# Hybrid block: SSD and differential attention, product-key experts, gated per-layer embedding

A Trainium2 kernel in raw Bass, and a series of changes to it. Each change is traced through the code, then its result is given.

The kernel runs five phases in turn: `mixer`, `retrieval`, `scoring`, `values` and `embedding`, all but `scoring` working on `h`, which holds 512 tokens as four tiles of 128 partitions. Each phase opens its own SBUF and PSUM tensors, allocates its own semaphores and writes one instruction stream per engine inside `nc.Block()`. In `mixer`, `retrieval` and `embedding`, `Banks` hands PSUM banks out in the order of a tile list: TensorE raises `pe_tile` once per tile, and a bank is taken again only after the semaphore named for its last reader. `Line` counts an engine's own increments so that the engine can wait for its own earlier results. At the end of a phase `new_sem.free()` clears the phase's semaphores and runs a barrier over all engines.

## The inputs

The reference program's inputs, by name, type and shape:

~~~text
x: float32 [1, 512, 1024]
p: float32 [1, 1, 512, 256]
positions: int32 [1, 512]
norm_mix_g: float32 [1, 1024]
w_in: float32 [1, 1024, 3080]
conv_w: float32 [1, 4, 1024]
conv_b: float32 [1, 1024]
dt_bias: float32 [1, 8]
a_log: float32 [1, 8]
d_skip: float32 [1, 8]
ssd_norm_g: float32 [1, 512]
q_norm_g: float32 [1, 64]
k_norm_g: float32 [1, 64]
lam_vecs: float32 [1, 4, 64]
diff_norm_g: float32 [1, 128]
w_out: float32 [1, 1024, 1024]
norm_ffn_g: float32 [1, 1024]
peer_wq: float32 [1, 1024, 2048]
peer_k1: float32 [1, 128, 128]
peer_k2: float32 [1, 128, 128]
peer_u: float32 [1, 16384, 1024]
peer_v: float32 [1, 16384, 1024]
ple_proj: float32 [1, 256, 1024]
ple_norm_g: float32 [1, 1024]
ple_gate_norm_g: float32 [1, 1024]
ple_gate_w: float32 [1, 1024, 1024]
~~~

## The kernel

This version passes the check below. Parts that the changes do not touch are left out, as marked.

~~~python
import math
from contextlib import ExitStack
import numpy as np
import concourse.bass as bass
from concourse import mybir
F32 = mybir.dt.float32
F32R = mybir.dt.float32r
I32 = mybir.dt.int32
U32 = mybir.dt.uint32
ALU = mybir.AluOpType
ACT = mybir.ActivationFunctionType
AX = mybir.AxisListType
P = 128
T = 512
D = 1024
TB = T // P
DC = D // P
HD = 64
SSD_H, SSD_G, SSD_N, SSD_W = 8, 2, 128, 512
HPG = SSD_H // SSD_G
TAPS = 4
DIFF_H = 4
CHUNK = 64
XBC_C = 1024 // P
PH, NK, TOPK = 8, 128, 16
LISTS = 2 * PH
PAIRS = PH * TOPK
ROW_LEN = [TOPK // (i + 1) for i in range(TOPK)]
CAND = sum(ROW_LEN)
LONG_ROWS = sum(n > 1 for n in ROW_LEN)
PLE = 256
EPS = 1e-6
LAM_INIT = 0.2
NEG = -1e30
LOWEST = -3.0e38
MAGIC = 12582912.0
# ... lines 37 to 40 left out
K_ID, K_TRI, K_NEG, K_IOTA, K_URO, K_NRO, K_INV = 0, 128, 256, 384, 512, 640, 704
K_END = 736
R_DTB, R_ALOG, R_DSK, R_QG, R_KG, R_LAM, R_DG, R_SG = 0, 8, 16, 24, 88, 152, 408, 536
R_END = 1048
C_MIX, C_FFN, C_GATE, C_CW, C_CB = 0, 8, 16, 24, 56
C_END = 64
UR = 4
GT = 32
STEP_TOK = 8
LOOP_A = 64
GRP = 4
class Line:
    def __init__(self, eng, sem):
        self.eng, self.sem, self.count, self.last = eng, sem, {}, None
    def did(self, ins, sem=None):
        sem = sem or self.sem
        n = self.count[id(sem)] = self.count.get(id(sem), 0) + 1
        ins.then_inc(sem, 1)
        self.last = (sem, n)
    def settle(self):
        self.eng.wait_ge(*self.last)
def col(ap, i):
    return ap[:, i:i + 1]
def spread_last(ap, n):
    return ap.unsqueeze(len(ap.shape)).to_broadcast([*ap.shape, n])
class Semaphores:
    def __init__(self, nc):
        self.nc, self.all = nc, []
    def __call__(self, name):
        self.all.append(self.nc.alloc_semaphore(name))
        return self.all[-1]
    def free(self):
        self.nc.clear_and_free_semaphores(self.all)
        self.nc.all_engine_barrier()
def mixer_tiles():
    out = []
    out += [(("xT", c), "nT_ready", c + 1) for c in range(DC)]
    out += [(("xbc", c), "conv_done", c + 1) for c in range(XBC_C)]
    out += [(("dt", 0), "dtraw_done", 1)]
    out += [(("q", t), "qk_roped", t + 1) for t in range(TB)]
    out += [(("k", t), "qk_roped", TB + t + 1) for t in range(TB)]
    out += [(("v", t), "v_ready", t + 1) for t in range(TB)]
    out += [(("z", t), "z_ready", t + 1) for t in range(TB)]
    out += [(("qkT", i), "qkT_ready", i + 1) for i in range(2 * DIFF_H)]
    for t in range(TB):
        out += [(("xsT", t), "xs_ready", t + 1), (("bT", t), "btok_ready", t + 1)]
    for t in range(TB):
        out += [(("cs", t), "ncs_ready", t + 1)]
        out += [(("csb", t, g), "decay_ready", 2 * t + g + 1) for g in range(SSD_G)]
        out += [(("cb", t), "m_ready", 2 * t + 2)]
        out += [(("y", t), "y_ready", t + 1)]
        if t:
            out += [(("yo", t), "y_ready", t + 1)]
        if t < TB - 1:
            out += [(("st", t), "state_ready", t + 1)]
    units = TB * DIFF_H
    for i in range(units + 2):
        if i < units:
            out += [(("s", i, c), "probs_ready", 2 * i + c + 1) for c in range(2)]
        if 0 <= i - 1 < units:
            out += [(("aT", i - 1), "attnT_ready", i)]
        if 0 <= i - 2:
            out += [(("o", i - 2), "o_ready", i - 1)]
    out += [(("yT", c), "yT_ready", c + 1) for c in range(DC)]
    out += [(("h", i), "h_ready", i + 1) for i in range(2 * TB)]
    return out
class Banks:
    def __init__(self, psum, tiles, sems, done):
        self.psum, self.sems, self.done = psum, sems, done
        self.index = {name: n for n, (name, _, _) in enumerate(tiles)}
        self.frees = [(s, v) for _, s, v in tiles]
        self.n = psum.shape[1]
    def at(self, *name):
        return self.psum[:, self.index[name] % self.n, :]
    def take(self, pe, *name):
        i = self.index[name] - self.n
        if i >= 0:
            s, v = self.frees[i]
            pe.wait_ge(self.sems[s], v)
        return self.at(*name)
    def filled(self, eng, *name):
        eng.wait_ge(self.done, self.index[name] + 1)
        return self.at(*name)
def mixer(nc, shared, io):
    h = shared["h"]
    con, cols = shared["con"], shared["cols"]
    NW, NRING = 8, 2
    new_sem = Semaphores(nc)
    with ExitStack() as ctx:
        sb = lambda n, s, d=F32: ctx.enter_context(nc.sbuf_tensor(n, s, d))
        names = ["nT_ready", "conv_done", "dtraw_done", "qk_roped", "v_ready", "z_ready", "qkT_ready", "xs_ready",
                 "btok_ready", "ncs_ready", "decay_ready", "m_ready", "y_ready", "state_ready", "probs_ready",
                 "attnT_ready", "o_ready", "yT_ready", "h_ready", "const_loaded", "x_loaded", "dtw_loaded", "pe_tile", "act_line",
                 "dve_line", "sumsq_ready", "ms_ready", "root_ready", "xn_ready", "sine_asked", "sine_ready",
                 "qksq_ready", "qkms_ready", "qkroot_ready", "qk_ready", "xbc_ready", "abs_ready", "edt_ready",
                 "dt_asked", "lam_asked", "lam_exp", "xdt_ready", "ecs_ready", "attn_ready", "bias_ready",
                 "fin_sq", "fin_ms", "fin_root", "mix_ready", "aexp_ready", "alog_go"]
        sem = {n: new_sem("m_" + n) for n in names}
        w_loaded = [new_sem(f"m_w_loaded{i}") for i in range(NRING)]
        psum = ctx.enter_context(nc.psum_tensor("m_psum", [P, 8, 512], F32))
        bank = Banks(psum, mixer_tiles(), sem, sem["pe_tile"])
        wring = sb("m_w", [P, NRING, DC, 512])
        wdt = sb("m_wdt", [P, DC, SSD_H])
        rows = sb("m_rows", [P, R_END])
        nT = sb("m_nT", [P, DC, T])
        mix = sb("m_mix", [P, TB, D])
        xbcT = sb("m_xbcT", [P, XBC_C, T])
        zs = sb("m_zs", [P, TB, SSD_W])
# ... lines 149 to 151 left out
        btok = sb("m_btok", [P, TB, SSD_G * SSD_N])
        tab = sb("m_tab", [P, 4, TB, 2, HD // 2])
        ang = sb("m_ang", [P, 5, TB, HD // 2])
        posf = sb("m_posf", [P, TB])
        posi = sb("m_posi", [P, TB], I32)
# ... lines 157 to 178 left out
        X_DT, X_NA, X_DA, X_NCS, X_ECS, X_A, X_B, X_C = range(8)
# ... lines 180 to 186 left out
        def _(sp):
# ... lines 188 to 191 left out
            sp.dma_start(rows[:, :], io["rows"]).then_inc(sem["const_loaded"], 16)
            sp.dma_start(posi[:, :], io["positions"]).then_inc(sem["const_loaded"], 16)
            sp.dma_start(wdt[:, :, :], io["w_dt"].rearrange("p (c n) -> p c n", c=DC)).then_inc(sem["dtw_loaded"], 16)
            last = [("xbc", 3), ("xbc", 7), ("q", TB - 1), ("k", TB - 1), ("v", TB - 1), ("z", TB - 1)]
            for n in range(NW):
                if n >= NRING:
                    sp.wait_ge(sem["pe_tile"], bank.index[last[n - NRING]] + 1)
                src = io["w_in"][n] if n < 6 else io["w_out"][n - 6]
                sp.dma_start(wring[:, n % NRING, :, :], src.rearrange("p (c n) -> p c n", c=DC)).then_inc(w_loaded[n % NRING], 16)
        @block.tensor
        def _(pe):
            def tile_done(ins):
                ins.then_inc(sem["pe_tile"], 1)
            def weights(n):
                pe.wait_ge(w_loaded[n % NRING], 16 * (n // NRING + 1))
                return wring[:, n % NRING, :, :]
            pe.wait_ge(sem["const_loaded"], 64)
# ... lines 209 to 328 left out
        def _(act):
# ... lines 330 to 342 left out
            for i in range(2 * TB):
                src = bank.filled(act, "qk"[i // TB], i % TB)
                if i:
                    act.wait_ge(sem["qkms_ready"], i)
                me.did(act.activation(sqj[:, :], src, ACT.Square), sem["qksq_ready"])
                act.wait_ge(sem["qkms_ready"], i + 1)
                me.did(act.activation(qks[:, 1, i, :], qks[:, 0, i, :], ACT.Sqrt), sem["qkroot_ready"])
            for t in range(TB):
# ... lines 351 to 414 left out
        def _(dve):
            me = Line(dve, sem["dve_line"])
            def step(ins, s=None):
                me.did(ins, s)
                me.settle()
# ... lines 420 to 446 left out
            for j in range(2):
                a0 = R_LAM + 128 * j
                me.did(dve.tensor_tensor_reduce(ropeA[:, 0, 64 * j:64 * j + 64], rows[:, a0:a0 + 64], rows[:, a0 + 64:a0 + 128], 1.0, 0.0,
                                                ALU.mult, ALU.add, col(lam, j)), None if j == 0 else sem["lam_asked"])
            me.settle()
            for c in range(XBC_C):
                src = bank.filled(dve, "xbc", c)
                tap = lambda k: col(cols, C_CW + TAPS * c + k)
                step(dve.tensor_scalar(xbcT[:, c, :], src, tap(3), col(cols, C_CB + c), ALU.mult, ALU.add))
                for k in (2, 1, 0):
                    s = 3 - k
                    step(dve.scalar_tensor_tensor(xbcT[:, c, s:T], src[:, 0:T - s], tap(k), xbcT[:, c, s:T], ALU.mult, ALU.add),
                         sem["conv_done"] if k == 0 else None)
            DT = lambda i: dts[:, i, :, :]
            src = bank.filled(dve, "dt", 0)
            bias = rows[:, R_DTB:R_DTB + 8].unsqueeze(1).to_broadcast([P, TB, 8])
            step(dve.tensor_tensor(DT(X_DT), src[:, 0:32].rearrange("p (t n) -> p t n", t=TB), bias, ALU.add), sem["dtraw_done"])
            step(dve.scalar_tensor_tensor(DT(X_A), DT(X_DT), -1.0, DT(X_DT), ALU.mult, ALU.max), sem["abs_ready"])
            for i in range(2 * TB):
                w, t = i // TB, i % TB
                src = bank.filled(dve, "qk"[w], t)
                dve.wait_ge(sem["qksq_ready"], i + 1)
                me.did(dve.tensor_reduce(qks[:, 2, i, :], sqj[:, :].rearrange("p (h d) -> p h d", d=HD), AX.X, ALU.add))
                me.settle()
                me.did(dve.tensor_scalar(qks[:, 0, i, :], qks[:, 2, i, :], 1.0 / HD, EPS, ALU.mult, ALU.add), sem["qkms_ready"])
                q4 = src.rearrange("p (h two r) -> p h two r", two=2, r=32)
                a4 = ropeA[:, i % 2, :].rearrange("p (h two r) -> p h two r", two=2, r=32)
                b4 = ropeB[:, i % 2, :].rearrange("p (h two r) -> p h two r", two=2, r=32)
                cosg = tab[:, 2 * w, t, :, :].unsqueeze(1).to_broadcast([P, 8, 2, 32])
                me.did(dve.tensor_tensor(a4, q4, cosg, ALU.mult))
                for half in range(2):
                    sing = tab[:, 2 * w + 1, t, half, :].unsqueeze(1).to_broadcast([P, 8, 32])
                    me.did(dve.tensor_tensor(b4[:, :, half, :], q4[:, :, 1 - half, :], sing, ALU.mult))
                me.settle()
                step(dve.tensor_tensor(ropeA[:, i % 2, :], ropeA[:, i % 2, :], ropeB[:, i % 2, :], ALU.add), sem["qk_roped"])
                dve.wait_ge(sem["qkroot_ready"], i + 1)
                step(dve.reciprocal(qks[:, 3, i, :], qks[:, 1, i, :]))
                step(dve.tensor_tensor(qn[:, t, w, :].rearrange("p (h d) -> p h d", d=HD), ropeA[:, i % 2, :].rearrange("p (h d) -> p h d", d=HD),
                                       spread_last(qks[:, 3, i, :], HD), ALU.mult), sem["qk_ready"])
            dve.wait_ge(sem["edt_ready"], 1)
            step(dve.tensor_scalar(DT(X_A), DT(X_B), 2.0, None, ALU.add))
            step(dve.reciprocal(DT(X_C), DT(X_A)))
            step(dve.tensor_tensor(DT(X_A), DT(X_B), DT(X_C), ALU.mult))
# ... lines 490 to 501 left out
            step(dve.tensor_scalar(lam[:, 5:6], lam[:, 4:5], LAM_INIT, None, ALU.subtract))
            h8 = lambda ap: ap.rearrange("p (h d) -> p h d", d=HD)
            for t in range(TB):
                src = bank.filled(dve, "cs", t)
                step(dve.tensor_scalar(dts[:, X_NCS, t, :], src[:, 0:SSD_H], -1.0, None, ALU.mult), sem["ncs_ready"])
                dve.wait_ge(sem["xs_ready"], t + 1)
                if t:
                    dve.wait_ge(sem["pe_tile"], bank.index[("st", t - 1)] + 1)
                step(dve.tensor_tensor(h8(xdt[:, :]), h8(xs[:, t, :]), spread_last(dts[:, X_DT, t, :], HD), ALU.mult), sem["xdt_ready"])
                dve.wait_ge(sem["decay_ready"], 2 * t + 2)
                dl = spread_last(dec[:, :, :, :].rearrange("p g r l -> p (g r) l")[:, :, P - 1], HD)
# ... lines 513 to 556 left out
            for b in range(TB):
                dve.wait_ge(sem["o_ready"], DIFF_H * (b + 1))
                for hh in range(DIFF_H):
                    o = qn[:, b, 0, hh * P:(hh + 1) * P]
                    me.did(dve.tensor_tensor_reduce(ropeA[:, b % 2, hh * P:(hh + 1) * P], o, o, 1.0, 0.0, ALU.mult, ALU.add,
                                                    col(ssq, 8 + 4 * b + hh)))
                me.settle()
            me.did(dve.tensor_scalar(msq[:, 0:8], ssq[:, 0:8], SSD_G / SSD_W, EPS, ALU.mult, ALU.add))
            step(dve.tensor_scalar(msq[:, 8:24], ssq[:, 8:24], 1.0 / P, EPS, ALU.mult, ALU.add), sem["fin_ms"])
            dve.wait_ge(sem["fin_root"], 1)
            step(dve.reciprocal(rstdq[:, 0:24], rootq[:, 0:24]))
# ... lines 568 to 573 left out
                for hh in range(DIFF_H):
                    me.did(dve.scalar_tensor_tensor(mix[:, t, SSD_W + hh * P:SSD_W + (hh + 1) * P], qn[:, t, 0, hh * P:(hh + 1) * P],
                                                    col(rstdq, 8 + 4 * t + hh), rows[:, R_DG:R_DG + P], ALU.mult, ALU.mult),
                           sem["mix_ready"] if hh == DIFF_H - 1 else None)
            for half in range(2):
                for t in range(TB):
                    src = bank.filled(dve, "h", half * TB + t)
                    hv = h[:, t, half * 512:(half + 1) * 512]
                    me.did(dve.tensor_tensor(hv, hv, src, ALU.add), sem["h_ready"])
    new_sem.free()
def retrieval(nc, shared, io):
    h, con, cols, hn_hi, hn_lo, scores = (shared[k] for k in ("h", "con", "cols", "hn_hi", "hn_lo", "scores"))
    new_sem = Semaphores(nc)
    with ExitStack() as ctx:
        sb = lambda n, s, d=F32: ctx.enter_context(nc.sbuf_tensor(n, s, d))
        names = ["sumsq_ready", "ms_ready", "root_ready", "xn_ready", "nT_ready", "lo_ready", "qT_ready", "scores_ready",
                 "k_loaded", "pe_tile", "act_line", "dve_line"]
        sem = {n: new_sem("r_" + n) for n in names}
        w_loaded = [new_sem(f"r_w_loaded{i}") for i in range(4)]
        psum = ctx.enter_context(nc.psum_tensor("r_psum", [P, 8, 512], F32))
        tiles = [(("nT", c), "nT_ready", 2 * (c + 1)) for c in range(DC)]
        tiles += [(("q", f), "qT_ready", f + 1) for f in range(LISTS)]
        tiles += [(("s", i), "scores_ready", i + 1) for i in range(TB * LISTS // 4)]
        bank = Banks(psum, tiles, sem, sem["pe_tile"])
        w = sb("r_w", [P, 4, DC, 512])
        keys = sb("r_keys", [P, 2, NK])
        qx = sb("r_qx", [P, LISTS, T])
        nT = sb("r_nT", [P, DC, T])
        small = sb("r_small", [P, 16])
        ss, ms, root, rstd = (small[:, 4 * i:4 * i + 4] for i in range(4))
        ident = con[:, K_ID:K_ID + P]
        xn = lambda t: qx[:, 2 * t:2 * t + 2, :].rearrange("p a n -> p (a n)")
        block = ctx.enter_context(nc.Block())
        @block.sync
        def _(sp):
            sp.dma_start(keys[:, :, :], io["keys"].rearrange("p (a k) -> p a k", a=2)).then_inc(sem["k_loaded"], 16)
            for n in range(4):
                sp.dma_start(w[:, n, :, :], io["w_q"][n].rearrange("p (c n) -> p c n", c=DC)).then_inc(w_loaded[n], 16)
        @block.tensor
        def _(pe):
# ... lines 614 to 619 left out
            pe.wait_ge(sem["nT_ready"], 2 * DC)
            for f in range(LISTS):
                if f % 4 == 0:
                    pe.wait_ge(w_loaded[f // 4], 16)
                out = bank.take(pe, "q", f)
                for d in range(DC):
                    last = pe.matmul(out, w[:, f // 4, d, (f % 4) * P:(f % 4 + 1) * P], nT[:, d, :], start=(d == 0), stop=(d == DC - 1))
                last.then_inc(sem["pe_tile"], 1)
            pe.wait_ge(sem["k_loaded"], 16)
            pe.wait_ge(sem["qT_ready"], LISTS)
            for i in range(TB * LISTS // 4):
                t, f0 = i // 4, (i % 4) * 4
# ... lines 632 to 636 left out
        def _(act):
# ... lines 638 to 642 left out
            for c in range(DC):
                src = bank.filled(act, "nT", c)
                me.did(act.activation(nT[:, c, :], src, ACT.Copy, scale=col(cols, C_FFN + c)), sem["nT_ready"])
                me.did(act.activation(hn_hi[:, c, :], src, ACT.Copy, scale=col(cols, C_FFN + c)), sem["nT_ready"])
            for f in range(LISTS):
                src = bank.filled(act, "q", f)
                me.did(act.copy(qx[:, f, :], src), sem["qT_ready"])
        @block.vector
        def _(dve):
            me = Line(dve, sem["dve_line"])
            dve.wait_ge(sem["sumsq_ready"], TB)
            me.did(dve.tensor_scalar(ms, ss, 1.0 / D, EPS, ALU.mult, ALU.add), sem["ms_ready"])
            dve.wait_ge(sem["root_ready"], 1)
            me.did(dve.reciprocal(rstd, root))
            me.settle()
            for t in range(TB):
                me.did(dve.tensor_scalar(xn(t), h[:, t, :], col(rstd, t), None, ALU.mult), sem["xn_ready"])
            for c in range(DC):
                dve.wait_ge(sem["nT_ready"], 2 * c + 2)
                me.did(dve.tensor_tensor(hn_lo[:, c, :], nT[:, c, :], hn_hi[:, c, :].bitcast(F32), ALU.subtract), sem["lo_ready"])
            for i in range(TB * LISTS // 4):
                src = bank.filled(dve, "s", i)
                me.did(dve.tensor_copy(scores[:, i // 4, (i % 4) * 4:(i % 4) * 4 + 4, :], src.rearrange("p (l k) -> p l k", k=NK)),
                       sem["scores_ready"])
    new_sem.free()
def scoring(nc, shared, io, act_dram, gate_dram):
    con, hn_hi, hn_lo, scores = (shared[k] for k in ("con", "hn_hi", "hn_lo", "scores"))
    WAITS = 23
    OPS = 1 + 5 * LISTS + 2 + 2 * (LONG_ROWS + 1) + 5 * PH + 2 + 6 + 4 + WAITS
    n_steps = NK
    new_sem = Semaphores(nc)
    with ExitStack() as ctx:
        sb = lambda n, s, d=F32: ctx.enter_context(nc.sbuf_tensor(n, s, d))
        S = lambda n: new_sem("s_" + n)
        ring = lambda n, k: [S(f"{n}{i}") for i in range(k)]
        u_loaded, hi_ready, lo_ready, u_scored, act_ready, act_stored = (
            ring(n, UR) for n in ("u_loaded", "hi_ready", "lo_ready", "u_scored", "act_ready", "act_stored"))
        spread_ready, gates_summed, gates_copied = (ring(n, 2) for n in ("spread_ready", "gates_summed", "gates_copied"))
        tile_stored = ring("tile_stored", 2)
        dve_line, act_line = S("dve_line"), S("act_line")
        exp_ready, found_ready, turned, turned_copied = (
            S(n) for n in ("exp_ready", "found_ready", "turned", "turned_copied"))
        psU = ctx.enter_context(nc.psum_tensor("s_psU", [P, UR, T], F32))
        psG = ctx.enter_context(nc.psum_tensor("s_psG", [P, 2, 2, 4, P], F32))
# ... lines 687 to 696 left out
        at = 0
        for name, n in (("s_cur", LISTS * NK), ("best", LISTS * TOPK), ("bestf", LISTS * TOPK), ("cand", 2 * PH * CAND), ("cid", PH * CAND)):
            cut[name] = work[:, 1, at:at + n]
            at += n
        assert at <= NK * GT and 4 * TOPK * CAND <= NK * GT
        s_cur = cut["s_cur"].rearrange("p (l k) -> p l k", l=LISTS)
        best, bestf = (cut[n].rearrange("p (l k) -> p l k", l=LISTS) for n in ("best", "bestf"))
        cand = cut["cand"].rearrange("p (a h c) -> p a h c", a=2, h=PH)
        cid = cut["cid"].rearrange("p (h c) -> p h c", h=PH)
        hold = sb("s_hold", [P, 1])
        besti = sb("s_besti", [P, LISTS, TOPK], U32)
        top = sb("s_top", [P, PH, TOPK])
        pos = sb("s_pos", [P, PH, TOPK], U32)
        posf = sb("s_posf", [P, PH, TOPK])
        idi = sb("s_idi", [P, 3, PAIRS], I32)
        found = sb("s_found", [P, TB, 3, PAIRS])
        zsum = sb("s_zsum", [P, 2, TB * PH])
        ident, iota = con[:, K_ID:K_ID + P], con[:, K_IOTA:K_IOTA + P]
        block = ctx.enter_context(nc.Block())
        @block.sync
        def _(sp):
            def load(step, s):
                sp.dma_start(u_raw[:, s, :], io["u_t"][step]).then_inc(u_loaded[s], 16)
# ... lines 720 to 733 left out
        def _(pool):
            with pool.Fori(0, n_steps // UR) as it:
                for s in range(UR):
                    pool.wait_ge(hi_ready[s], it + 1)
                    pool.wait_ge(u_scored[s], it)
                    pool.tensor_tensor(u_lo[:, s, :], u_raw[:, s, :], u_hi[:, s, :].bitcast(F32), ALU.subtract).then_inc(lo_ready[s], 1)
        @block.tensor
        def _(pe):
            def score(it, s):
                pe.wait_ge(lo_ready[s], it + 1)
                pe.wait_ge(act_ready[s], it)
                for n, (uu, hh) in enumerate(((u_hi, hn_hi), (u_hi, hn_lo), (u_lo, hn_hi))):
                    for d in range(DC):
                        last = pe.matmul(psU[:, s, :], uu[:, s, d * P:(d + 1) * P], hh[:, d, :],
                                         start=(n == 0 and d == 0), stop=(n == 2 and d == DC - 1))
                last.then_inc(u_scored[s], 1)
# ... lines 750 to 768 left out
        def _(act):
            def split(it, s):
                act.wait_ge(u_loaded[s], 16 * it + 16)
                act.wait_ge(u_scored[s], it)
                act.wait_ge(lo_ready[s], it)
                act.copy(u_hi[:, s, :], u_raw[:, s, :]).then_inc(hi_ready[s], 1)
            def gelu(it, s):
                act.wait_ge(u_scored[s], it + 1)
                act.wait_ge(act_stored[s], 16 * it)
                act.activation(acts[:, s, :], psU[:, s, :], ACT.Gelu).then_inc(act_ready[s], 1)
            split(0, 0)
            split(0, 1)
            with act.Fori(0, LOOP_A // UR) as it:
                for s in range(UR):
                    split(it + (s + 2) // UR, (s + 2) % UR)
                    gelu(it, s)
            act.wait_ge(dve_line, TB * OPS)
            act.activation(found[:, :, 2, :], found[:, :, 2, :], ACT.Exp).then_inc(exp_ready, 1)
            last = n_steps - LOOP_A
# ... lines 788 to 807 left out
            for tile in range(2):
                act.wait_ge(tile_stored[tile], 16 * n_it)
        @block.vector
        def _(dve):
            def retrieve(t):
                me = Line(dve, dve_line)
                did = me.did
                def wait():
                    dve.wait_ge(dve_line, me.count[id(dve_line)] + t * OPS)
                    did(dve.memset(hold[:, :], 0.0))
                did(dve.tensor_copy(s_cur[:, :, :], scores[:, t, :, :]))
                wait()
                for l in range(LISTS):
                    did(dve.max(best[:, l, 0:8], s_cur[:, l, :]))
                wait()
                for l in range(LISTS):
                    did(dve.max_index(besti[:, l, 0:8], best[:, l, 0:8], s_cur[:, l, :]))
                wait()
                for l in range(LISTS):
                    did(dve.match_replace(s_cur[:, l, :], best[:, l, 0:8], s_cur[:, l, :], LOWEST))
                wait()
                for l in range(LISTS):
                    did(dve.max(best[:, l, 8:16], s_cur[:, l, :]))
                wait()
                for l in range(LISTS):
                    did(dve.max_index(besti[:, l, 8:16], best[:, l, 8:16], s_cur[:, l, :]))
                wait()
# ... lines 835 to 840 left out
                for out, src in ((cand[:, 0, :, :], b4), (cid, i4)):
                    at = 0
                    for i in range(LONG_ROWS):
                        n = ROW_LEN[i]
                        did(dve.tensor_tensor(out[:, :, at:at + n], src[:, :, 1, 0:n], src[:, :, 0, i:i + 1].to_broadcast([P, PH, n]), ALU.add))
                        at += n
                    did(dve.tensor_tensor(out[:, :, at:CAND], src[:, :, 0, LONG_ROWS:TOPK],
                                          src[:, :, 1, 0:1].to_broadcast([P, PH, TOPK - LONG_ROWS]), ALU.add))
                wait()
# ... lines 850 to 884 left out
            with dve.Fori(0, TB) as t:
                retrieve(t)
            done = TB * OPS
            def step(ins):
                nonlocal done
                ins.then_inc(dve_line, 1)
                done += 1
                dve.wait_ge(dve_line, done)
            dve.wait_ge(exp_ready, 1)
            e3 = found[:, :, 2, :].rearrange("p t (h k) -> p t h k", h=PH)
            z2 = zsum[:, :, :].rearrange("p a (t h) -> p a t h", t=TB)
            step(dve.tensor_reduce(z2[:, 0, :, :], e3, AX.X, ALU.add))
            step(dve.reciprocal(zsum[:, 1, :], zsum[:, 0, :]))
            dve.tensor_tensor(e3, e3, spread_last(z2[:, 1, :, :], TOPK), ALU.mult).then_inc(found_ready, 1)
# ... lines 899 to 904 left out
            with dve.Fori(0, (n_steps - LOOP_A) // 8) as j:
                for k in range(8):
                    par = k % 2
                    tok = lambda a: spread_last(pair[:, a, bass.ds(j * (8 * STEP_TOK) + k * STEP_TOK, STEP_TOK)], P)
                    dve.wait_ge(gates_summed[par], 4 * j + k // 2)
                    first = dve.tensor_tensor(onehot[:, par, 0, :, :], iota3, tok(0), ALU.is_equal)
                    first.then_inc(dve_line, 1)
                    dve.wait_ge(dve_line, 16 * j + (done + 2 * k + 1))
                    dve.tensor_tensor(onehot[:, par, 0, :, :], onehot[:, par, 0, :, :], tok(2), ALU.mult).then_inc(dve_line, 1)
                    dve.tensor_tensor(onehot[:, par, 1, :, :], iota3, tok(1), ALU.is_equal).then_inc(spread_ready[par], 1)
    new_sem.free()
def values(nc, shared, io, act_dram, gate_dram):
    h = shared["h"]
    n_grp = NK // GRP
    OUTS = 2 * TB
    new_sem = Semaphores(nc)
    with ExitStack() as ctx:
        sb = lambda n, s, d=F32: ctx.enter_context(nc.sbuf_tensor(n, s, d))
        S = lambda n: new_sem("v_" + n)
        ring = lambda n, k: [S(f"{n}{i}") for i in range(k)]
        v_loaded, vhi_ready, vlo_ready = (ring(n, GRP) for n in ("v_loaded", "vhi_ready", "vlo_ready"))
        in_loaded, wg_ready, whi_ready, wlo_ready = (ring(n, 2) for n in ("in_loaded", "wg_ready", "whi_ready", "wlo_ready"))
        out_ready = [ring(f"out_ready{par}_", OUTS) for par in range(2)]
        out_added = ring("out_added", OUTS)
        group_done = [out_ready[par][OUTS - 1] for par in range(2)]
        ps = ctx.enter_context(nc.psum_tensor("v_ps", [P, OUTS, 512], F32))
        v_raw = sb("v_raw", [P, GRP, D])
        v_hi = sb("v_hi", [P, 2, GRP, D], F32R)
# ... lines 933 to 936 left out
        w_lo = sb("v_wlo", [P, 2, GRP, T], F32R)
        block = ctx.enter_context(nc.Block())
        @block.sync
        def _(sp):
            def group(g, it, par, first):
                if not first:
                    sp.wait_ge(wlo_ready[par], it)
                sp.dma_start(a_in[:, par, :, :], act_dram[bass.ds(g * GRP, GRP)].rearrange("i p t -> p i t")).then_inc(in_loaded[par], 16)
                sp.dma_start(g_in[:, par, :, :, :], gate_dram[:, :, bass.ds(g * GRP, GRP), :].rearrange("g p i t -> p g i t")).then_inc(in_loaded[par], 16)
                for n in range(GRP):
                    if not (first and par == 0):
                        sp.wait_ge(vlo_ready[n], 2 * it + par)
                    sp.dma_start(v_raw[:, n, :], io["v_t"][g * GRP + n]).then_inc(v_loaded[n], 16)
# ... lines 950 to 955 left out
        def _(pool):
            with pool.Fori(0, n_grp // 2) as it:
                for par in range(2):
                    pool.wait_ge(group_done[par], it)
                    for n in range(GRP):
                        pool.wait_ge(vhi_ready[n], 2 * it + par + 1)
                        pool.tensor_tensor(v_lo[:, par, n, :], v_raw[:, n, :], v_hi[:, par, n, :].bitcast(F32), ALU.subtract)\
                            .then_inc(vlo_ready[n], 1)
        @block.scalar
        def _(act):
            with act.Fori(0, n_grp // 2) as it:
                for par in range(2):
                    act.wait_ge(group_done[par], it)
                    act.wait_ge(wlo_ready[par], it)
                    act.wait_ge(wg_ready[par], it + 1)
                    act.copy(w_hi[:, par, :, :], a_in[:, par, :, :]).then_inc(whi_ready[par], 1)
                    for n in range(GRP):
                        act.wait_ge(v_loaded[n], 32 * it + 16 * par + 16)
                        act.copy(v_hi[:, par, n, :], v_raw[:, n, :]).then_inc(vhi_ready[n], 1)
# ... lines 975 to 991 left out
            def weights(it, par):
                dve.wait_ge(in_loaded[par], 32 * it + 32)
                a4 = a_in[:, par, :, :].rearrange("p i (g t) -> p i g t", t=GT)
                g4 = g_in[:, par, :, :, :].rearrange("p g i t -> p i g t")
                dve.tensor_tensor(a4, a4, g4, ALU.mult).then_inc(wg_ready[par], 1)
            def low(it, par):
                dve.wait_ge(whi_ready[par], it + 1)
                dve.tensor_tensor(w_lo[:, par, :, :], a_in[:, par, :, :], w_hi[:, par, :, :].bitcast(F32), ALU.subtract).then_inc(wlo_ready[par], 1)
            def add(it, par, o):
                hv = h[:, o // 2, (o % 2) * 512:(o % 2) * 512 + 512]
                dve.wait_ge(out_ready[par][o], it + 1)
                dve.wait_ge(out_added[o], 2 * it + par)
                dve.tensor_tensor(hv, hv, ps[:, o, :], ALU.add).then_inc(out_added[o], 1)
            def groups(it, final):
                for par in range(2):
                    if not (final and par == 1):
                        weights(it + par, 1 - par)
                        low(it + par, 1 - par)
                    for o in range(OUTS):
                        add(it, par, o)
            weights(0, 0)
            low(0, 0)
            with dve.Fori(0, n_grp // 2 - 1) as it:
                groups(it, False)
            groups(n_grp // 2 - 1, True)
    new_sem.free()
def embedding(nc, shared, io, out):
    h, con, cols = (shared[k] for k in ("h", "con", "cols"))
    PC = PLE // P
    new_sem = Semaphores(nc)
    with ExitStack() as ctx:
        sb = lambda n, s, d=F32: ctx.enter_context(nc.sbuf_tensor(n, s, d))
        names = ["p_loaded", "g_loaded", "pT_ready", "e_ready", "e_scaled", "sumsq_ready", "ms_ready", "root_ready", "xn_ready",
                 "nT_ready", "gate_ready", "added", "stored", "pe_tile", "act_line", "dve_line", "wp_loaded"]
        sem = {n: new_sem("e_" + n) for n in names}
        w_loaded = [new_sem(f"e_w_loaded{i}") for i in range(2)]
        psum = ctx.enter_context(nc.psum_tensor("e_psum", [P, 8, 512], F32))
        tiles = [(("pT", c), "pT_ready", c + 1) for c in range(PC)]
        tiles += [(("e", i), "e_ready", 2 * i + 2) for i in range(2 * TB)]
        tiles += [(("nT", c), "nT_ready", c + 1) for c in range(DC)]
        tiles += [(("g", i), "gate_ready", i + 1) for i in range(2 * TB)]
        bank = Banks(psum, tiles, sem, sem["pe_tile"])
        w = sb("e_w", [P, 2, DC, 512])
        wp = sb("e_wp", [P, PC, D])
        pin = sb("e_p", [P, TB, PLE])
# ... lines 1037 to 1044 left out
        ident = con[:, K_ID:K_ID + P]
        block = ctx.enter_context(nc.Block())
        @block.sync
        def _(sp):
            sp.dma_start(pin[:, :, :], io["p"].rearrange("(t p) d -> p t d", p=P)).then_inc(sem["p_loaded"], 16)
            sp.dma_start(wp[:, :, :], io["w_ple"].rearrange("p (c n) -> p c n", c=PC)).then_inc(sem["wp_loaded"], 16)
            sp.dma_start(gain[:, :], io["ple_gain"]).then_inc(sem["g_loaded"], 16)
            for n in range(2):
                sp.dma_start(w[:, n, :, :], io["w_gate"][n].rearrange("p (c n) -> p c n", c=DC)).then_inc(w_loaded[n], 16)
            for half in range(2):
                for t in range(TB):
                    sp.wait_ge(sem["added"], half * TB + t + 1)
                    sp.dma_start(out[t * P:(t + 1) * P, half * 512:(half + 1) * 512], h[:, t, half * 512:(half + 1) * 512])\
                        .then_inc(sem["stored"], 16)
            sp.wait_ge(sem["stored"], 16 * 2 * TB)
        @block.tensor
        def _(pe):
# ... lines 1062 to 1082 left out
            for half in range(2):
                pe.wait_ge(w_loaded[half], 16)
                for t in range(TB):
                    out_ = bank.take(pe, "g", half * TB + t)
# ... lines 1087 to 1114 left out
        def _(dve):
            me = Line(dve, sem["dve_line"])
            def step(ins, s=None):
                me.did(ins, s)
                me.settle()
            dve.wait_ge(sem["sumsq_ready"], TB)
            step(dve.tensor_scalar(st[:, 1, 0:TB], st[:, 0, 0:TB], 1.0 / D, EPS, ALU.mult, ALU.add), sem["ms_ready"])
            dve.wait_ge(sem["root_ready"], 1)
            step(dve.reciprocal(st[:, 3, 0:TB], st[:, 2, 0:TB]))
            for t in range(TB):
                me.did(dve.tensor_scalar(xn[:, t, :], h[:, t, :], st[:, 3, t:t + 1], None, ALU.mult), sem["xn_ready"])
            dve.wait_ge(sem["e_ready"], 4 * TB)
            step(dve.tensor_reduce(st[:, 7, 0:TB], st[:, 4, :].rearrange("p (t a) -> p t a", a=2), AX.X, ALU.add))
            step(dve.tensor_scalar(st[:, 5, 0:TB], st[:, 7, 0:TB], 1.0 / D, EPS, ALU.mult, ALU.add), sem["ms_ready"])
            dve.wait_ge(sem["root_ready"], 2)
            step(dve.reciprocal(st[:, 7, 4:8], st[:, 6, 0:TB]))
            dve.wait_ge(sem["g_loaded"], 16)
            for t in range(TB):
                me.did(dve.scalar_tensor_tensor(e[:, t, :], e[:, t, :], st[:, 7, 4 + t:5 + t], gain[:, :], ALU.mult, ALU.mult))
            me.settle()
            for i in range(2 * TB):
                half, t = i // TB, i % TB
                dve.wait_ge(sem["gate_ready"], i + 1)
                step(dve.tensor_tensor(gate[:, i, :], gate[:, i, :], e[:, t, half * 512:(half + 1) * 512], ALU.mult))
                hv = h[:, t, half * 512:(half + 1) * 512]
                me.did(dve.tensor_tensor(hv, hv, gate[:, i, :], ALU.add), sem["added"])
    new_sem.free()
def block_kernel(nc, io, out):
    act_dram = nc.dram_tensor("act_scratch", [NK, P, T], F32, kind="Internal").ap()
    gate_dram = nc.dram_tensor("gate_scratch", [T // GT, P, NK, GT], F32, kind="Internal").ap()
    with ExitStack() as ctx:
        sb = lambda c, n, s, d=F32: c.enter_context(nc.sbuf_tensor(n, s, d))
        shared = {"h": sb(ctx, "h", [P, TB, D]), "con": sb(ctx, "con", [P, K_END]), "cols": sb(ctx, "cols", [P, C_END])}
        mixer(nc, shared, io)
        with ExitStack() as mid:
            shared["hn_hi"] = sb(mid, "hn_hi", [P, DC, T], F32R)
            shared["hn_lo"] = sb(mid, "hn_lo", [P, DC, T], F32R)
            shared["scores"] = sb(mid, "scores", [P, TB, LISTS, NK])
            retrieval(nc, shared, io)
            scoring(nc, shared, io, act_dram, gate_dram)
        values(nc, shared, io, act_dram, gate_dram)
        embedding(nc, shared, io, out)
def constants():
    con = np.zeros((P, K_END), np.float32)
    i = np.arange(P)
    con[:, K_ID:K_ID + P] = i[:, None] == i[None, :]
    con[:, K_TRI:K_TRI + P] = i[:, None] <= i[None, :]
    con[:, K_NEG:K_NEG + P] = np.where(i[:, None] > i[None, :], NEG, 0.0)
    con[:, K_IOTA:K_IOTA + P] = i[None, :]
    con[:, K_URO:K_URO + P] = i[None, :] < CHUNK
    con[:, K_NRO:K_NRO + CHUNK] = NEG
    con[:, K_INV:K_INV + HD // 2] = 1.0 / (10000.0 ** (np.arange(0, HD, 2) / HD)).astype(np.float32)
    return con
def by_feature(g):
    g = np.asarray(g)
    n = g.shape[0] // P
    return np.ascontiguousarray(g.reshape(n, P, -1).transpose(1, 0, 2).reshape(P, -1))
def weight_tiles(w, width=512):
    return np.ascontiguousarray(np.stack([by_feature(w[:, a:a + width]) for a in range(0, w.shape[1], width)]))
def kernel(**inputs):
    from concourse import bacc
    from concourse.bass_utils import run_bass_kernel_spmd
    a = {k: np.asarray(v) for k, v in inputs.items()}
    one = {k: v[0] for k, v in a.items() if k not in ("x", "positions")}
    w_in = one["w_in"]
    z0, x0, t0, q0 = 0, SSD_W, SSD_W + 1024, SSD_W + 1024 + SSD_H
    cut = [w_in[:, x0:x0 + 512], w_in[:, x0 + 512:x0 + 1024], w_in[:, q0:q0 + 512], w_in[:, q0 + 512:q0 + 1024],
           w_in[:, q0 + 1024:q0 + 1536], w_in[:, z0:z0 + 512]]
    line = np.concatenate([one["dt_bias"], one["a_log"], one["d_skip"], one["q_norm_g"], one["k_norm_g"], one["lam_vecs"].reshape(-1),
                           one["diff_norm_g"], one["ssd_norm_g"]])
    arrays = {
        "x": a["x"][0], "positions": a["positions"].reshape(TB, P).T, "p": one["p"][0],
        "consts": constants(),
        "rows": np.ascontiguousarray(np.broadcast_to(line, (P, R_END))),
        "cols": np.concatenate([by_feature(one["norm_mix_g"][:, None]), by_feature(one["norm_ffn_g"][:, None]),
                                by_feature(one["ple_gate_norm_g"][:, None]), by_feature(one["conv_w"].T),
                                by_feature(one["conv_b"][:, None])], axis=1),
        "w_in": np.stack([by_feature(c) for c in cut]),
        "w_dt": by_feature(w_in[:, t0:q0]),
        "w_out": weight_tiles(one["w_out"]),
        "w_q": weight_tiles(one["peer_wq"]),
        "keys": np.concatenate([one["peer_k1"].T, one["peer_k2"].T], axis=1),
        "u_t": one["peer_u"].reshape(NK, NK, DC, P).transpose(1, 3, 2, 0).reshape(NK, P, DC * P),
        "v_t": one["peer_v"].reshape(NK, NK, D).transpose(1, 0, 2),
        "w_ple": by_feature(one["ple_proj"]),
        "ple_gain": np.broadcast_to(one["ple_norm_g"], (P, D)),
        "w_gate": weight_tiles(one["ple_gate_w"]),
    }
    arrays = {f"in_{k}": np.ascontiguousarray(v) for k, v in arrays.items()}
    nc = bacc.Bacc("TRN2", target_bir_lowering=False, num_devices=1)
    io = {k[3:]: nc.dram_tensor(k, v.shape, mybir.dt.from_np(v.dtype), kind="ExternalInput").ap() for k, v in arrays.items()}
    out = nc.dram_tensor("out_h", (T, D), F32, kind="ExternalOutput").ap()
    block_kernel(nc, io, out)
    r = run_bass_kernel_spmd(nc, [arrays], core_ids=[0])
    return r.results[0]["out_h"].reshape(1, T, D)
~~~

## The check

Each version is built for the chip and then run in the instruction-level simulator with its race detector on. The run must end, and the outputs must be finite and agree with the reference within bounds. A version can fail by a data race (a PSUM bank conflict among them), a semaphore race, a deadlock, NaN or inf, wrong values, a read of memory that it has not written, or a refusal by the build. The simulator fills memory that was never written with NaN and refuses most reads of bytes that still belong to an earlier tile.

## Change 1, to the kernel above

~~~diff
--- before.py
+++ after.py
@@ -667,8 +667,7 @@
     new_sem.free()
 def scoring(nc, shared, io, act_dram, gate_dram):
     con, hn_hi, hn_lo, scores = (shared[k] for k in ("con", "hn_hi", "hn_lo", "scores"))
-    WAITS = 23
-    OPS = 1 + 5 * LISTS + 2 + 2 * (LONG_ROWS + 1) + 5 * PH + 2 + 6 + 4 + WAITS
+    OPS = 1 + 5 * LISTS + 2 + 2 * (LONG_ROWS + 1) + 5 * PH + 2 + 6 + 4
     n_steps = NK
     new_sem = Semaphores(nc)
     with ExitStack() as ctx:
@@ -814,7 +813,7 @@
                 did = me.did
                 def wait():
                     dve.wait_ge(dve_line, me.count[id(dve_line)] + t * OPS)
-                    did(dve.memset(hold[:, :], 0.0))
+                    dve.wait_ge(dve_line, 1)
                 did(dve.tensor_copy(s_cur[:, :, :], scores[:, t, :, :]))
                 wait()
                 for l in range(LISTS):
~~~

The change replaces the `hold` memset inside `wait()` with a second `dve.wait_ge(dve_line, 1)` and takes `WAITS` out of `OPS`. Two things are to be checked: whether `OPS` equals the number of `dve_line` increments that one pass of `retrieve` makes, and whether the waits alone order each group of `retrieve` after the results it reads.

In the kernel each call of `wait()` raised `dve_line` once through `did(dve.memset(hold[:, :], 0.0))`, and `WAITS = 23` is the term of `OPS` for those calls. With `LISTS` 16, `LONG_ROWS` 8 and `PH` 8, the sum was 1 + 80 + 2 + 18 + 40 + 2 + 6 + 4 + 23 = 176. That sum was exact. The new line increments nothing, so the increments and `OPS` both fall by 23, to 153.

Pass `t` starts with `t * 153` increments issued. The first `wait()` asks for 1 + t * 153, the second for 17 + t * 153, the third for 33 + t * 153. Each figure is everything issued so far, so every earlier `did` has completed. The Trainium skill, on VectorE, names a semaphore between two operations as one of the things that remove a stale same-engine read. The memset supplied no operand to the printed groups, and `dve.wait_ge(dve_line, 1)` asks for no more than the line above it.

Verdict: it passes the check.

Result: the version passed the check.

## Change 2, on top of change 1

This one passes the check and is taken as given; later changes start from it.

~~~diff
--- before.py
+++ after.py
@@ -702,7 +702,6 @@
         best, bestf = (cut[n].rearrange("p (l k) -> p l k", l=LISTS) for n in ("best", "bestf"))
         cand = cut["cand"].rearrange("p (a h c) -> p a h c", a=2, h=PH)
         cid = cut["cid"].rearrange("p (h c) -> p h c", h=PH)
-        hold = sb("s_hold", [P, 1])
         besti = sb("s_besti", [P, LISTS, TOPK], U32)
         top = sb("s_top", [P, PH, TOPK])
         pos = sb("s_pos", [P, PH, TOPK], U32)
~~~

## Change 3, on top of change 2

~~~diff
--- before.py
+++ after.py
@@ -1021,8 +1021,8 @@
         sb = lambda n, s, d=F32: ctx.enter_context(nc.sbuf_tensor(n, s, d))
         names = ["p_loaded", "g_loaded", "pT_ready", "e_ready", "e_scaled", "sumsq_ready", "ms_ready", "root_ready", "xn_ready",
                  "nT_ready", "gate_ready", "added", "stored", "pe_tile", "act_line", "dve_line", "wp_loaded"]
-        sem = {n: new_sem("e_" + n) for n in names}
-        w_loaded = [new_sem(f"e_w_loaded{i}") for i in range(2)]
+        sem = {n: ctx.enter_context(nc.semaphore("e_" + n)) for n in names}
+        w_loaded = [ctx.enter_context(nc.semaphore(f"e_w_loaded{i}")) for i in range(2)]
         psum = ctx.enter_context(nc.psum_tensor("e_psum", [P, 8, 512], F32))
         tiles = [(("pT", c), "pT_ready", c + 1) for c in range(PC)]
         tiles += [(("e", i), "e_ready", 2 * i + 2) for i in range(2 * TB)]
@@ -1136,7 +1136,6 @@
                 step(dve.tensor_tensor(gate[:, i, :], gate[:, i, :], e[:, t, half * 512:(half + 1) * 512], ALU.mult))
                 hv = h[:, t, half * 512:(half + 1) * 512]
                 me.did(dve.tensor_tensor(hv, hv, gate[:, i, :], ALU.add), sem["added"])
-    new_sem.free()
 def block_kernel(nc, io, out):
     act_dram = nc.dram_tensor("act_scratch", [NK, P, T], F32, kind="Internal").ap()
     gate_dram = nc.dram_tensor("gate_scratch", [T // GT, P, NK, GT], F32, kind="Internal").ap()
@@ -1181,7 +1180,7 @@
     line = np.concatenate([one["dt_bias"], one["a_log"], one["d_skip"], one["q_norm_g"], one["k_norm_g"], one["lam_vecs"].reshape(-1),
                            one["diff_norm_g"], one["ssd_norm_g"]])
     arrays = {
-        "x": a["x"][0], "positions": a["positions"].reshape(TB, P).T, "p": one["p"][0],
+        "x": a["x"][0], "positions": a["positions"].reshape(1, T), "p": one["p"][0],
         "consts": constants(),
         "rows": np.ascontiguousarray(np.broadcast_to(line, (P, R_END))),
         "cols": np.concatenate([by_feature(one["norm_mix_g"][:, None]), by_feature(one["norm_ffn_g"][:, None]),
~~~

The change takes the semaphores of `embedding` from `nc.semaphore` contexts without a closing free, and passes `positions` as one row of `T` values. Two things are to be checked: whether every semaphore of `embedding` reads zero before its first wait, and whether the load into `posi` matches its shape and puts position `t * P + p` at partition `p`, column `t`.

In the version it starts from, `values` ends in `new_sem.free()`, which clears its semaphores and then runs `all_engine_barrier()`, as the earlier phases do. The semaphores that `embedding` takes are cleared or unused, so they read zero. The first place holds.

`posi` is `[P, TB]`, 128 by 4, and the load is still `sp.dma_start(posi[:, :], io["positions"])`. The source is now one contiguous row of 512 integers. Both sides hold 512 elements, so the copy is complete, and it fills `posi` row by row, four integers to a partition: partition `p`, column `t` receives position 4p + t.

The kernel's layout needs position 128t + p there. `reshape(TB, P).T` arranged the bytes that way, and `out[t * P:(t + 1) * P, ...]` shows that partition `p` of tile `t` is token 128t + p. The two indices agree only at p = 0, t = 0 and at p = 127, t = 3. Token 1 gets position 4 and token 128 gets position 1. The rotary factors `cosg` and `sing`, taken from `tab` by tile `t`, turn q and k by other tokens' angles, so the attention scores and the output are wrong.

Verdict: it gives wrong values.

Result: the version gave wrong values.

~~~text
output 0 (1, 512, 1024): relative error 9.824e-01 (under 2e-2 is asked for); farthest at (0, 164, 551): -14.813405990600586 for 2.802997589111328
~~~

## Change 4, on top of change 2

~~~diff
--- before.py
+++ after.py
@@ -135,8 +135,8 @@
                  "qksq_ready", "qkms_ready", "qkroot_ready", "qk_ready", "xbc_ready", "abs_ready", "edt_ready",
                  "dt_asked", "lam_asked", "lam_exp", "xdt_ready", "ecs_ready", "attn_ready", "bias_ready",
                  "fin_sq", "fin_ms", "fin_root", "mix_ready", "aexp_ready", "alog_go"]
-        sem = {n: new_sem("m_" + n) for n in names}
-        w_loaded = [new_sem(f"m_w_loaded{i}") for i in range(NRING)]
+        sem = {n: ctx.enter_context(nc.semaphore("m_" + n)) for n in names}
+        w_loaded = [ctx.enter_context(nc.semaphore(f"m_w_loaded{i}")) for i in range(NRING)]
         psum = ctx.enter_context(nc.psum_tensor("m_psum", [P, 8, 512], F32))
         bank = Banks(psum, mixer_tiles(), sem, sem["pe_tile"])
         wring = sb("m_w", [P, NRING, DC, 512])
@@ -465,10 +465,6 @@
             for i in range(2 * TB):
                 w, t = i // TB, i % TB
                 src = bank.filled(dve, "qk"[w], t)
-                dve.wait_ge(sem["qksq_ready"], i + 1)
-                me.did(dve.tensor_reduce(qks[:, 2, i, :], sqj[:, :].rearrange("p (h d) -> p h d", d=HD), AX.X, ALU.add))
-                me.settle()
-                me.did(dve.tensor_scalar(qks[:, 0, i, :], qks[:, 2, i, :], 1.0 / HD, EPS, ALU.mult, ALU.add), sem["qkms_ready"])
                 q4 = src.rearrange("p (h two r) -> p h two r", two=2, r=32)
                 a4 = ropeA[:, i % 2, :].rearrange("p (h two r) -> p h two r", two=2, r=32)
                 b4 = ropeB[:, i % 2, :].rearrange("p (h two r) -> p h two r", two=2, r=32)
@@ -477,7 +473,9 @@
                 for half in range(2):
                     sing = tab[:, 2 * w + 1, t, half, :].unsqueeze(1).to_broadcast([P, 8, 32])
                     me.did(dve.tensor_tensor(b4[:, :, half, :], q4[:, :, 1 - half, :], sing, ALU.mult))
-                me.settle()
+                dve.wait_ge(sem["qksq_ready"], i + 1)
+                step(dve.tensor_reduce(qks[:, 2, i, :], sqj[:, :].rearrange("p (h d) -> p h d", d=HD), AX.X, ALU.add))
+                step(dve.tensor_scalar(qks[:, 0, i, :], qks[:, 2, i, :], 1.0 / HD, EPS, ALU.mult, ALU.add), sem["qkms_ready"])
                 step(dve.tensor_tensor(ropeA[:, i % 2, :], ropeA[:, i % 2, :], ropeB[:, i % 2, :], ALU.add), sem["qk_roped"])
                 dve.wait_ge(sem["qkroot_ready"], i + 1)
                 step(dve.reciprocal(qks[:, 3, i, :], qks[:, 1, i, :]))
~~~

The change takes the semaphores of `mixer` from `nc.semaphore` contexts and moves the `sqj` reduction, with its `qksq_ready` wait, behind the rotary products. Two things are to be checked: whether the semaphores of `retrieval` read zero at their start, and whether the `Square` on `act` and the products on `dve` may read one bank with no wait between them.

`sem` and `w_loaded` of `mixer` now come from `ctx`, so `new_sem.all` holds none of them and the closing `new_sem.free()` clears none of them. `retrieval` allocates only after that call. The second place lies inside `mixer`, so it is met first.

`mixer_tiles` lists 8 `xT`, 8 `xbc` and 1 `dt` tiles ahead of `("q", 0)`, which has index 17 and bank 17 % 8 = 1. At i = 0 `act` waits for `pe_tile` at 18, skips the `if i:` wait, and runs `ACT.Square` on that bank. `dve` passes `bank.filled(dve, "qk"[w], t)` at the same 18 and runs three products on `q4`, a view of the same bank. `dve.wait_ge(sem["qksq_ready"], i + 1)` now stands behind these products, and `Square` waits for none of them.

Both reads cover 128 partitions of bank 1 with neither ordered before the other. The Trainium skill, on PSUM, says that two engines on one bank and quadrant collide, reads included, and that colliding reads mostly return wrong data. The race is real on the chip.

Verdict: it fails with a data race.

Result: the version failed with a data race.

~~~text
PsumBankConflict: PSUM bank conflict (core 0): Activation READ(m_psum) and the earlier DVE READ(m_psum) both use PSUM bank 1, partitions 0-31, and nothing orders them: the earlier instruction is DVE instruction #66 and engine Activation is only synchronized with DVE instructions through #37. Two engines may not access one 2048-byte PSUM bank within the same 32-partition quadrant at the same time, reads included and whether or not their bytes overlap (here partitions 0-127 on DVE and 0-127 on Activation): the bank is one single-ported RAM per partition and the hardware does not arbitrate. On trn2 the NEFF runs to completion and NRT reports TRAINIUM_NC_ERROR_TYPE_PSUM_COLLISION (NRT_EXEC_COMPLETED_WITH_ERR, code 1004), a colliding read can return corrupted data and a colliding Activation or DVE write is mostly dropped; measured for every pairing of a PE write, an Activation read or write and a DVE read or write in one block, clean across quadrants and across banks. Order the two with a semaphore wait, or put them on different banks. (neuron-cc's scheduler fences such pairs, in a pass concourse does not run; Tile serializes the accesses to each PSUM bank.)
[cut]
~~~
